# Two-block token mixer network with adaptive modulation and gated feed-forward layers

A Trainium2 kernel in Tile, and a series of changes to it. Each change is traced through the code, then its result is given.

The kernel streams weight panels from HBM in the order fixed by `plan_weights`. `weights` checks that order with an assertion, splits panels into high and low float32r parts, and loads ten, later four, plan entries ahead, mostly into three `raw` slots; `self.also` lists further DMAs that go with a plan entry. TensorE accumulates in two PSUM pools of four slots each, `pm` under tag `mm` and `pc` under tag `ch`, while ScalarE and VectorE apply gates, norms and scans. In `mixer1`, generators such as `gla`, `fill0` and `ada` are interleaved so that their instructions mix in the code. Tile's dependency tracking orders reads, writes and slot reuse, and `manual_schedule` blocks fix the order on the engines they name.

## The kernel

This version passes the check below. Parts that the changes do not touch are left out, as marked.

~~~python
from itertools import chain
import numpy as np
import concourse.bass as bass
from concourse import mybir
F32 = mybir.dt.float32
F32R = mybir.dt.float32r
I32 = mybir.dt.int32
AF = mybir.ActivationFunctionType
ALU = mybir.AluOpType
AX = mybir.AxisListType
PSUM = bass.MemoryType.PSUM
EPS = 1e-6
NEG = -(2.0 ** 127)
HD = 128 ** -0.5
WB = 6
def view(a, dims):
    return bass.AP(a.tensor, a.offset, [list(a.ap[0])] + [list(d) for d in dims])
def bcol(a, n):
    return view(a, [[0, n]])
VEC = {}
_n = 0
for _name, _w in (
# ... lines 23 to 28 left out
NV = _n
ROW = {"b_fox": 0, "dt": 8, "a_log": 12}
NR = 16
CST = {"eye": 0, "ones": 128, "fold": 256, "low": 272, "triu": 400, "lev": 528, "lev6": 976, "ind": 1104}
NC = 1104 + 64
# ... lines 34 to 55 left out
def run_steps(steps):
    for f in steps:
        f()
def interleave(main, fill, ratio=1.0):
    owed = 0.0
    alive = True
    for _ in main:
        owed += ratio
        while alive and owed >= 1.0:
            owed -= 1.0
            alive = next(fill, StopIteration) is not StopIteration
    for _ in fill:
        pass
class Net:
    def __init__(self, tc, A, out, dbg=None):
        self.tc, self.nc, self.A, self.out, self.dbg = tc, tc.nc, A, out, dbg or {}
# ... lines 72 to 74 left out
    def plan_weights(self):
        A, plan = self.A, []
        def add(key, ap, split=True):
            plan.append((key, ap, split))
        ada = iter(range(8, 24))
        self.ada_after = [0, 0, 0, 2, 2, 2, 2, 2, 1, 1, 1, 1, 0, 0]
        add(("ada", 0), A["w_ada"][0], False)
        for j, n in enumerate(self.ada_after):
            n += 2 * (j == 3)
            add(("in1", j), A["w_in1"][j])
            if j == 1:
                for i in range(1, 8):
                    add(("ada", i), A["w_ada"][i], False)
            for _ in range(n):
                i = next(ada)
                add(("ada", i), A["w_ada"][i], False)
        for j in range(4):
            add(("out1", j), A["w_out1"][j])
# ... lines 93 to 126 left out
    def _load(self):
        key, ap, _ = self.plan[self.loaded]
        n = ap.shape[1]
        t = self.place.pop(key)() if key in self.place else self.wraw.tile([128, n], F32, tag="raw", name="raw")
# ... lines 131 to 135 left out
    def _split(self):
# ... lines 137 to 140 left out
        if sp:
            raw = self.raw.pop(key)
            parts = []
            if key[0] == "in2s":
                both = self.whi.tile([128, 8, 2, 16], F32R, tag="hi", name="both")
# ... lines 146 to 148 left out
            for at in range(0, n, 1024):
# ... lines 150 to 152 left out
                if key in self.home:
                    hi, lo = (p.tile([128, 1024], F32R, tag=tag, name="wh") for p, tag in self.home[key][at // 1024])
                else:
                    hi = whi.tile([128, c.stop - at], F32R, tag="hi", name="hi")
                    lo = wlo.tile([128, c.stop - at], F32R, tag="lo", name="lo")
# ... lines 158 to 166 left out
        self.ready += 1
    def weights(self, key, look=1):
        assert self.plan[self.used][0] == key, (self.plan[self.used][0], key)
        self.used += 1
        while self.ready < min(self.used + look, len(self.plan)):
            self._split()
        while self.loaded < min(self.used + (10 if self.used < 8 else 4), len(self.plan)):
            self._load()
        return self.split.pop(key) if self.plan[self.used - 1][2] else self.raw.pop(key)
    def mm3(self, ps, wh, wl, xh, xl, start, stop):
        mm = self.nc.tensor.matmul
        mm(ps, wh, xh, start=start, stop=False)
        mm(ps, wl, xh, start=False, stop=False)
        mm(ps, wh, xl, start=False, stop=stop)
    @staticmethod
    def block(parts, i):
        c = slice(i % 8 * 128, i % 8 * 128 + 128)
        return [t[:, c] for t in parts[i // 8]]
    @staticmethod
    def rows_of(parts, k, cols):
        n = 1024 // cols
        c = slice(k % n * cols, k % n * cols + cols)
        return [t[:, c] for t in parts[k // n]]
    def product(self, ps, parts, b0, K, xh, xl, tok=slice(0, 256)):
        for k in range(K):
            wh, wl = self.block(parts, b0 + k)
            self.mm3(ps, wh, wl, xh[:, k, tok], xl[:, k, tok], k == 0, k == K - 1)
    def panel(self, key, xh, xl, look=1):
        parts = self.weights(key, look)
        ps = self.pm.tile([128, 2, 256], F32, tag="mm", name="ps")
# ... lines 197 to 199 left out
    def pair(self, i, cols=256):
        return [self.hp.tile([128, 8, cols], F32R, tag=f"h{i}{p}", name=f"h{i}{p}") for p in "hl"]
# ... lines 202 to 204 left out
    def two_wide(self, keys, xh, xl, n, mid):
        parts = [self.weights(key, 2 - i) for i, key in enumerate(keys)]
        ps = [[self.pm.tile([128, n], F32, tag="mm", name="psw") for _ in range(2)] for _ in keys]
# ... lines 208 to 219 left out
    def two_panels(self, keys, xh, xl, mid=None):
        parts = [self.weights(key, 2 - i) for i, key in enumerate(keys)]
        ps = [self.pm.tile([128, 2, 256], F32, tag="mm", name="ps") for _ in keys]
# ... lines 223 to 239 left out
    def tokens(self, parts, xh, xl, b):
        ps = self.pm.tile([128, 256], F32, tag="mm", name="psv")
# ... lines 242 to 246 left out
    def rsqrt(self, r, x, n):
        nc = self.nc
        c = r.shape[1]
        v, t = (self.small.tile([128, c], F32, tag=t, name=t) for t in ("rv", "rt"))
# ... lines 251 to 259 left out
    def table(self, func, after):
        t = self.small.tile([128, 1], F32, tag="tbl", name="tbl")
        self.nc.scalar.activation(t[:], after, func, bias=self.eps[:], scale=0.0)
    def token_sums(self, acc):
        st = self.pc.tile([128, 2], F32, tag="ch", name="st")
# ... lines 265 to 269 left out
    def rstd(self, acc, n):
        r = self.small.tile([128, 2], F32, tag="rstd", name="r")
        self.rsqrt(r[:], self.token_sums(acc)[:], n)
        return r
# ... lines 274 to 278 left out
    def keep(self, ps):
        t = self.small.tile([128, 256], F32, tag="bcs", name="bcs", bufs=1)
        self.nc.scalar.copy(t[:], ps[:])
        return t
    def spread(self, cols):
        nc = self.nc
        dg = self.small.tile([128, 256], F32, tag="diag", name="dg", bufs=1)
        for b in range(2):
            nc.vector.tensor_scalar(dg[:, b * 128 : b * 128 + 128], self.eye, cols[:, b : b + 1], None, ALU.mult)
        ps = self.pc.tile([128, 256], F32, tag="ch", name="bc")
        nc.tensor.matmul(ps[:], self.ones, dg[:], start=True, stop=True)
        return ps
    def square_add(self, acc, x, first, gain=1.0, pool=None):
# ... lines 292 to 294 left out
        else:
            sq = pool.tile([128, 256], F32, tag="w", name="sq", bufs=5) if pool else self.small.tile([128, 256], F32, tag="sq", name="sq")
# ... lines 297 to 301 left out
    def norm_split(self, x, bc, gain, hh, hl, shift=None, ks=range(8)):
        nc = self.nc
        for k in ks:
            h = self.small.tile([128, 256], F32, tag="h", name="h")
            nc.vector.scalar_tensor_tensor(h[:], x[:, k], gain[:, k : k + 1], bc[:], ALU.mult, ALU.mult)
            if shift is None:
                self.hilo(hh[:, k], hl[:, k], h[:])
            else:
                sh = shift[:, k : k + 1]
                nc.scalar.activation(hh[:, k], h[:], AF.Identity, bias=sh)
                nc.vector.scalar_tensor_tensor(hl[:, k], h[:], sh, hh[:, k].bitcast(F32), ALU.add, ALU.subtract)
    def build(self):
        tc, nc, A = self.tc, self.nc, self.A
        from contextlib import ExitStack
        with ExitStack() as es:
            pool = lambda name, bufs, **kw: es.enter_context(tc.tile_pool(name=name, bufs=bufs, **kw))
            self.cpool = pool("cst", 1)
            self.wraw, self.whi, self.wlo = pool("wraw", 3), pool("whi", 4), pool("wlo", 4)
            self.small = pool("small", 2)
            self.res = pool("res", 2)
            self.hp = pool("h", 1)
            self.extra = None
            self.pm, self.pc = pool("pm", 4, space=PSUM), pool("pc", 4, space=PSUM)
            self.plan_weights()
            x = self.res.tile([128, 8, 256], F32, tag="x", name="x")
            nc.sync.dma_start(x[:].rearrange("p k t -> p (k t)"), A["xT"])
            vec = self.cpool.tile([128, NV], F32, name="vec")
            first = VEC["norm_ffn"]
            nc.sync.dma_start(vec[:, 0:first], A["vec"][:, 0:first])
            self.V = lambda name, n, at=0: vec[:, VEC[name] + at : VEC[name] + at + n]
            cst = self.cpool.tile([128, NC], F32, name="cst")
            nc.sync.dma_start(cst[:, 0:272], A["cst"][:, 0:272])
            self.also["ada", 9] = [(vec[:, first:NV], A["vec"][:, first:NV]), (cst[:, 272:NC], A["cst"][:, 272:NC])]
            C = lambda name, n=128: cst[:, CST[name] : CST[name] + n]
            self.eye, self.ones, self.low, self.triu = C("eye"), C("ones"), C("low"), C("triu")
            self.ones_low = C("ones", 256)
            self.lev = lambda n: C("lev6") if n == 6 else cst[:, CST["lev"] + 64 * n : CST["lev"] + 64 * n + 64]
            self.eye_c = cst[:, CST["lev"] + 384 : CST["lev"] + 448]
            self.ind = cst[:, CST["ind"] : CST["ind"] + 64]
            self.fold = cst[:, CST["fold"] : CST["fold"] + 16]
            self.eps = self.cpool.tile([128, 1], F32, name="eps")
            nc.vector.memset(self.eps[:], EPS)
            self.rows = self.cpool.tile([128, NR], F32, name="rows")
            self.also["in1", 6] = [(self.rows[:], A["rows"])]
            self.mod = self.cpool.tile([128, 48], F32, name="mod")
            x1 = self.mixer1(x)
            x2 = self.ffn1(x1)
            x3 = self.mixer2(x2)
            with tc.tile_pool(name="ple", bufs=1) as P, tc.tile_pool(name="plew", bufs=2) as W2:
                p = P.tile([128, 2, 256], F32, name="p")
                nc.scalar.dma_start(p[:].rearrange("p k t -> p (k t)"), A["pT"])
                ph = P.tile([128, 2, 256], F32R, name="ph")
                pl = P.tile([128, 2, 256], F32R, name="pl")
# ... lines 355 to 357 left out
    def mixer1(self, x):
        tc, nc, A, V = self.tc, self.nc, self.A, self.V
        ctxp = tc.tile_pool(name="mix1", bufs=1)
        P = ctxp.__enter__()
        work = tc.tile_pool(name="mix1w", bufs=2)
        W2 = work.__enter__()
        ctx = []
        def ctx_tile():
            ctx.append(P.tile([128, 8, 256], F32, tag="ctx", name="ctx"))
            return ctx[0][:].rearrange("p k t -> p (k t)")
        self.also["in1", 3] = [(ctx_tile, A["ctxT"])]
        sgu = P.tile([128, 1024], F32, name="sgu")
        wsp = P.tile([128, 4, 128], F32, name="wsp")
        bsp = P.tile([1, 512], F32, name="bsp")
        bs = P.tile([33, 512], F32R, name="bs")
        nc.gpsimd.memset(bs[:].bitcast(F32), 0.0)
        one = P.tile([33, 128], F32R, name="one")
        nc.gpsimd.memset(one[:].bitcast(F32), 1.0)
        self.also["in1", 5] = [(sgu[:], A["sgu"]), (wsp[:].rearrange("p h q -> p (h q)"), A["w_sp"]), (bsp[:], A["b_sp"])]
        self.home["in1", 1] = [[(P, "gv"), (P, "ug")], [(P, "S"), (P, "f1")]]
        for k, tag in enumerate(("K", "Kc", "vt", "ctx")):
            self.place["ada", k] = lambda tag=tag: P.tile([128, 2048], F32, tag=tag, name="ada0")
        cs = P.tile([128, 8, 32], F32, name="cs")
        nc.vector.memset(cs[:], 0.0)
        self.table(AF.Silu, self.eps[:])
        def squares(t):
            acc = [self.small.tile([128, 256], F32, tag="acc", name="acc") for _ in range(2)]
            for k in range(8):
                self.square_add(acc[k % 2][:], t[:, k], k < 2, 1.0, W2)
            return acc
        def ada0(t):
            w = self.weights(("ada", t), t < 7) if t else w0
            ps = self.pc.tile([128, 256], F32, tag="ch", name="psa")
            for k in range(8):
                j = 32 * (k % 4)
                nc.tensor.matmul(ps[j : j + 32], cs[:, k], w[:, 256 * k : 256 * k + 256], start=k < 4, stop=k >= 4, tile_position=(0, j))
            r = W2.tile([128, 256], F32, tag="w", name="adar", bufs=5)
            nc.scalar.copy(r[:], ps[:])
            yield
            pt = self.pc.tile([128, 2, 2], F32, tag="ch", name="pta")
            for m in range(2):
                nc.tensor.matmul(pt[:, m], r[:, 128 * m : 128 * m + 128], self.fold[:, 0:2], start=True, stop=True)
            nc.vector.tensor_tensor(view(modc[:, 0, t : t + 1], [[16, 2], [8, 2]]), view(pt[:, 0, 0:1], [[1, 2], [2, 2]]),
                                    view(V("b_ada", 1, t), [[0, 2], [8, 2]]), ALU.add)
            a = view(A1[:, 0, t : t + 1], [[8, 2]])
            nc.vector.scalar_tensor_tensor(a, view(modc[:, 0, 8 + t : 9 + t], [[16, 2]]), 1.0, bcol(V("norm_mix", 1, t), 2), ALU.add, ALU.mult)
        def ada(g):
            ps = (self.pc if g == 1 else self.pm).tile([128, 512], F32, tag="ch" if g == 1 else "mm", name="psa")
            for k in range(8):
                w = self.weights(("ada", 8 * g + k))
                for j in range(4):
                    nc.tensor.matmul(ps[32 * j : 32 * j + 32], cs[:, k], w[:, 512 * j : 512 * j + 512],
                                     start=k == 0, stop=k == 7, tile_position=(0, 32 * j))
                if k < 7:
                    yield
            r = W2.tile([128, 512], F32, tag="w", name="adar", bufs=5)
            nc.scalar.copy(r[:], ps[:])
            pt = self.pc.tile([128, 4, 4], F32, tag="ch", name="pta")
            for m in range(4):
                nc.tensor.matmul(pt[:, m], r[:, 128 * m : 128 * m + 128], view(self.eye, [[32, 4]]), start=True, stop=True)
            nc.vector.tensor_tensor(self.mod[:, 16 * g : 16 * g + 16].rearrange("p (j m) -> p m j", j=4), pt[:],
                                    V("b_ada", 16, 16 * g).rearrange("p (j m) -> p m j", j=4), ALU.add)
            yield
        modc = P.tile([128, 2, 16], F32, name="modc")
        A1 = P.tile([128, 2, 8], F32, name="A1")
        hh, hl = self.pair(0)
        hc, lc = self.pair(1)
        def gate_tiles():
            return [self.pm.tile([128, 512], F32, tag="mm", name="psf") for _ in range(2)]
        def gates(j):
            parts = self.weights(("in1", j))
            tiles = gate_tiles()
            for c, h, l in ((slice(0, 256), hh, hl), (slice(256, 512), hc, lc)):
                for m in range(2):
                    self.product(tiles[m][:, c], parts, 8 * m, 8, h, l)
            gated(j, tiles)
        def two_gates(js):
            parts, tiles = [], []
            for j in js:
                parts.append(self.weights(("in1", j)))
                tiles.append(gate_tiles())
                for m in range(2):
                    self.product(tiles[-1][m][:, 0:256], parts[-1], 8 * m, 8, hh, hl)
                    yield
            def row_block(i, m, k):
                wh, wl = self.block(parts[i], 8 * m + k)
                self.mm3(tiles[i][m][:, 256:512], wh, wl, hc[:, k], lc[:, k], k == 0, k == 7)
            for k in range(5):
                for i in range(2):
                    for m in range(2):
                        row_block(i, m, k)
            for i in range(2):
                for m in range(2):
                    for k in range(5, 8):
                        row_block(i, m, k)
                gated(js[i], tiles[i])
                yield
        def gated(j, tiles):
            g, d = divmod(j - 2, 2)
            f = fs[g]
            for m, ps in enumerate(tiles):
                at = (2 * g + m) * 256
                c = slice(at, at + 256)
                nc.scalar.activation(f[:, d, m * 256 : m * 256 + 256], ps[:, 0:256], AF.Sigmoid)
                nc.scalar.activation(K[:, d, c], ps[:, 0:256], AF.Sigmoid, scale=-1.0)
                fc = W2.tile([128, 256], F32, tag="fc", name="fc")
                nc.scalar.activation(fc[:], ps[:, 256:512], AF.Sigmoid)
                nc.scalar.activation(Kc[:, d, c], ps[:, 256:512], AF.Sigmoid, scale=-1.0)
                if d == 0:
                    rev = view(fc[:, 255:256], [[-1, 256]])
                    nc.vector.tensor_tensor_scan(rev, rev, rev, 1.0, ALU.mult, ALU.min)
                    nc.vector.tensor_tensor(Kc[:, d, at : at + 255], Kc[:, d, at : at + 255], fc[:, 1:256], ALU.mult)
                else:
                    nc.vector.tensor_tensor_scan(fc[:], fc[:], fc[:], 1.0, ALU.mult, ALU.min)
                    nc.vector.tensor_tensor(Kc[:, d, at + 1 : at + 256], Kc[:, d, at + 1 : at + 256], fc[:, 0:255], ALU.mult)
        def queries(g, ps):
            sg = W2.tile([128, 2, 256], F32, tag="w", name="sg", bufs=5)
            nc.scalar.activation(sg[:], ps[:], AF.Sigmoid)
            q = qt[:, g * 512 : g * 512 + 512]
            nc.vector.scalar_tensor_tensor(q, ps[:].rearrange("p a b -> p (a b)"), HD,
                                           sg[:].rearrange("p a b -> p (a b)"), ALU.mult, ALU.mult)
        def values(j, dst, blocks, func):
            parts = self.weights(("in1", j))
            half = (j % 2) * 256
            for b in range(blocks):
                ps = self.tokens(parts, hh, hl, b) if b < 2 else self.tokens(parts, hc, lc, b - 2)
                nc.scalar.activation(dst[:, b, half : half + 256], ps[:], func)
        def gla(g):
            at = g * 512
            f = fs[g]
            q = qt[:, at : at + 512]
            sg = S[:, 4 * g : 4 * g + 4]
            mul = lambda o, a, b: nc.vector.tensor_tensor(o, a, b, ALU.mult)
            ksum = W2.tile([128, 512], F32, tag="w", name="ksum", bufs=5)
            nc.vector.tensor_tensor(ksum[:], K[:, 0, at : at + 512], K[:, 1, at : at + 512], ALU.add)
            ps = self.pc.tile([128, 4, 128], F32, tag="ch", name="pss")
            for i in range(4):
                c = slice(i * 128, i * 128 + 128)
                nc.tensor.matmul(ps[:, i], ksum[:, c], q[:, c], start=True, stop=True)
            mul(sg, ps[:], view(self.eye, [[0, 4], [1, 128]]))
            mul(Q[:, 0, at : at + 512], q, f[:, 1])
            mul(Q[:, 1, at : at + 512], q, f[:, 0])
            yield
            tot = [f[:, 0], f[:, 1]]
            for n in range(8):
                B = 1 << n
                nb = 512 // (2 * B)
                kx = W2.tile([128, 512], F32, tag="w", name="kx", bufs=5)
                nc.scalar.copy(view(kx[:, 0:1], [[2 * B, nb], [B, 2], [1, B]]),
                               view(K[:, 0, at : at + 1], [[2 * B, nb], [1024 + B, 2], [1, B]]))
                ps = self.pc.tile([128, 4, 128], F32, tag="ch", name="pss")
                for i in range(4):
                    if n < 7:
                        qa = view(Q[:, 0, at + 128 * i : at + 128 * i + 1], [[2 * B, 64 // B], [1024 + B, 2], [1, B]])
                    elif i % 2 == 0:
                        qa = Q[:, 1, at + 128 * i + 128 : at + 128 * i + 256]
                    else:
                        qa = Q[:, 0, at + 128 * i - 128 : at + 128 * i]
                    nc.tensor.matmul(ps[:, i], kx[:, i * 128 : i * 128 + 128], qa, start=True, stop=True)
                if n < 6:
                    for r in (slice(0, 64), slice(64, 128)):
                        nc.vector.copy_predicated(sg[r, :, r], view(self.lev(n)[r], [[0, 4], [1, 64]]).bitcast(I32), ps[r, :, r])
                elif n == 6:
                    nc.vector.copy_predicated(sg, view(self.lev(6), [[0, 4], [1, 128]]).bitcast(I32), ps[:])
                else:
                    nc.scalar.copy(Sx[g], ps[:])
                two = lambda a, second: view(a[:, (B if second else 0) : (B if second else 0) + 1], [[2 * B, nb], [1, B]])
                one = lambda a, second: view(a[:, (1 if second else 0) : (1 if second else 0) + 1], [[2, nb], [0, B]])
                qf, qb = Q[:, 1, at : at + 512], Q[:, 0, at : at + 512]
                kf, kb = K[:, 0, at : at + 512], K[:, 1, at : at + 512]
                mul(two(qf, 1), two(qf, 1), one(tot[0], 0))
                mul(two(qb, 0), two(qb, 0), one(tot[1], 1))
                if n < 7:
                    mul(two(kf, 0), two(kf, 0), one(tot[0], 1))
                    mul(two(kb, 1), two(kb, 1), one(tot[1], 0))
                    new = []
                    for d in range(2):
                        t = W2.tile([128, nb], F32, tag=f"tot{n}", name="tot")
                        mul(t[:], view(tot[d][:, 0:1], [[2, nb]]), view(tot[d][:, 1:2], [[2, nb]]))
                        new.append(t[:])
                    tot = new
                yield
        self.head_sums = {}
        def outputs(g):
            st = self.pc.tile([128, 2, 2], F32, tag="ch", name="ost")
            for h in (2 * g, 2 * g + 1):
                at = h * 256
                sc = W2.tile([128, 2, 256], F32, tag="w", name="sc", bufs=5)
                ps = self.pc.tile([128, 2, 256], F32, tag="ch", name="psc")
# ... lines 547 to 552 left out
                po = self.pc.tile([128, 256], F32, tag="ch", name="po")
# ... lines 554 to 560 left out
                sq = self.small.tile([128, 256], F32, tag="sq", name="sq")
# ... lines 562 to 566 left out
        def heads(g):
            st = self.head_sums[g]
            r = self.small.tile([128, 4], F32, tag="rstd4", name="r4")
# ... lines 570 to 577 left out
        def zgates(j):
            g = j - 12
            ps = self.panel(("in1", j), hh, hl)
            sg = W2.tile([128, 2, 256], F32, tag="w", name="sg", bufs=5)
# ... lines 582 to 588 left out
        def spatial():
            self.hilo(bs[0:1], bs[32:33], bsp[:])
            for b in range(2):
                st = W2.tile([128, 4, 6], F32, tag="bst", name="bst")
                mv = W2.tile([128, 4, 2], F32, tag="bmv", name="bmv")
# ... lines 594 to 597 left out
                rs = W2.tile([128, 4], F32, tag="brs", name="brs")
                nc.scalar.activation(rs[:], mv[:, :, 1], AF.Sqrt, bias=self.eps[:])
                nc.vector.reciprocal(rs[:], rs[:])
                y = W2.tile([128, 512], F32, tag="w", name="lny", bufs=5)
# ... lines 602 to 607 left out
                ps = self.pc.tile([128, 4, 128], F32, tag="ch", name="psz")
# ... lines 609 to 611 left out
                om = W2.tile([128, 4, 128], F32, tag="w", name="om", bufs=5)
# ... lines 613 to 615 left out
                yield
        def more(j):
            for _ in range(self.ada_after[j]):
                next(later)
        def fill():
            for j in (8, 9):
                values(j, gv, 2, AF.Gelu)
                more(j)
                yield
            for j in (10, 11):
                ugates(j)
                more(j)
                yield
            sp = spatial()
            for j in (12, 13):
                for _ in range(2):
                    next(sp, None)
                zgates(j)
                yield
        def fill0():
            for j in (4, 5):
                gates(j)
                more(j)
                yield
            for j in (6, 7):
                values(j, vt, 4, AF.Copy)
                more(j)
                yield
        def main1():
            o = outputs(0)
            for i, _ in enumerate(gla(1)):
                if i % 4 == 1:
                    next(o, None)
                yield
            yield from o
            yield from outputs(1)
        EN = mybir.EngineType
        mods = [ada0(t) for t in range(8)]
        pq = [self.pm.tile([128, 2, 256], F32, tag="mm", name="ps") for _ in range(2)]
        def row_block(k, j):
            for m in range(2):
                wh, wl = self.block(parts[j], 8 * m + k)
                self.mm3(pq[j][:, m], wh, wl, hh[:, k], hl[:, k], k == 0 and m == 0, k == 7 and m == 1)
        with tc.manual_schedule(engines={EN.PE, EN.Activation, EN.DVE}):
            warm = W2.tile([128, 256], F32, tag="w", name="warm", bufs=5)
            nc.vector.memset(warm[:], 0.0)
            def busy(n):
                ps = self.pc.tile([128, 256], F32, tag="ch", name="psw")
                for _ in range(n):
                    nc.tensor.matmul(ps[:], warm[:, 0:128], warm[:], start=True, stop=True)
            busy(8)
            acc = squares(x)
            nc.scalar.activation(cs[:, :, 0], V("c", 8), AF.Silu)
            nc.scalar.activation(cs[:, :, 1], V("c_ctx", 8), AF.Silu)
            r = self.rstd(acc, 1024)
            self.put_off = []
            w0 = self.weights(("ada", 0), 3)
            (h0, l0), (h1, l1), (h2, l2), (h3, l3) = self.put_off
            self.put_off = None
            parts = [self.weights(("in1", j), 2 - j) for j in range(2)]
            h0()
            next(mods[0])
# ... lines 678 to 683 left out
            l1()
            row_block(0, 0)
            next(mods[1])
            h2()
            l2()
            h3()
            l3()
            row_block(0, 1)
        with tc.manual_schedule(engines={EN.PE}):
            steps = [[("m", 1), ("m", 2), ("m", 2), ("m", 3), ("x", 1)]]
            for n in range(4, 8):
                steps.append([("m", n - 1), ("m", n), ("x", n - 2)])
            steps.append([("m", 7), ("x", 6), ("x", 7)])
            for kind, k in chain(*steps):
                if kind == "m":
                    next(mods[k], None)
                else:
                    self.norm_split(x, bcx, A1[:, 0], hh, hl, modc[:, 0, 0:8], [k])
                    for j in range(2):
                        row_block(k, j)
        self.dump("modc", modc[:])
        fs = [P.tile([128, 2, 512], F32, tag=f"f{g}", name="f") for g in range(2)]
        K = P.tile([128, 2, 1024], F32, tag="K", name="K")
        Kc = P.tile([128, 2, 1024], F32, tag="Kc", name="Kc")
        Q = P.tile([128, 2, 1024], F32, tag="ctx", name="Q")
        qt = P.tile([128, 1024], F32, tag="qt", name="qt")
        vt = P.tile([128, 4, 512], F32, tag="vt", name="vt")
        gv = P.tile([128, 2, 512], F32, tag="gv", name="gv")
        ug = P.tile([128, 4, 256], F32, tag="ug", name="ug")
        S = P.tile([128, 8, 128], F32, tag="S", name="S")
        Sx, oT = [], []
        for g in range(2):
            so = P.tile([128, 8, 128], F32, tag=f"f{g}", name="so")
            Sx.append(so[:, 0:4])
            oT.append(so[:, 4:8].rearrange("p (h b) t -> p h (b t)", h=2))
        sz = P.tile([128, 4, 256], F32, tag="qt", name="sz")
        for g in range(2):
            queries(g, pq[g])
        later = chain(ada(1), ada(2))
        with tc.manual_schedule(engines={EN.PE}):
            first = two_gates((2, 3))
            next(first)
            next(first)
            acc = squares(ctx[0])
            next(first)
            r = self.rstd(acc, 1024)
            next(first)
            self.norm_split(ctx[0], self.keep(self.spread(r)), A1[:, 1], hc, lc, modc[:, 1, 0:8])
            next(later)
            next(later)
            for _ in first:
                pass
            more(3)
# ... lines 737 to 741 left out
        x1 = self.res.tile([128, 8, 256], F32, tag="x", name="x1")
        acc = self.small.tile([128, 256], F32, tag="acc", name="acc", bufs=2)
        A2 = self.small.tile([128, 8], F32, tag="A2", name="A2", bufs=1)
# ... lines 745 to 762 left out
    def head_norm(self, o, s, hh, hl):
        nc = self.nc
        st = self.pc.tile([4, 256], F32, tag="ch", name="hst")
        for h in range(4):
            sq = self.small.tile([128, 256], F32, tag="sq", name="sq")
            nc.scalar.activation(sq[:], o[h], AF.Square)
            nc.tensor.matmul(st[:], self.ind[:, 15 - h : 19 - h], sq[:], start=h == 0, stop=h == 3)
        r = self.small.tile([4, 256], F32, tag="hrs", name="hrs", bufs=1)
# ... lines 771 to 776 left out
        for h in range(4):
            bc = self.pc.tile([128, 256], F32, tag="ch", name="hbc")
            nc.tensor.matmul(bc[:], bcol(self.pick[:, h : h + 1], 128), self.rr[:], start=True, stop=True)
            t = self.small.tile([128, 256], F32, tag="h", name="h")
            nc.vector.tensor_tensor(t[:], o[h], bc[:], ALU.mult)
            self.hilo(hh[:, h], hl[:, h], t[:])
    def ffn1(self, x1):
        tc, nc, V = self.tc, self.nc, self.V
        x2 = self.res.tile([128, 8, 256], F32, tag="x", name="x2")
        with (tc.tile_pool(name="ffn1", bufs=1) as P, tc.tile_pool(name="ffn1w", bufs=2) as W2,
              tc.tile_pool(name="ffn1h", bufs=4) as xhi, tc.tile_pool(name="ffn1l", bufs=4) as xlo):
            self.extra = ("up1",), xhi, xlo
            ah = P.tile([128, 22, 256], F32R, name="ah")
            al = P.tile([128, 22, 256], F32R, name="al")
            def gated(j, a, g, ba=None):
                g = g.rearrange("p (r c) -> p r c", r=4)
                acc = W2.tile([128, 4, 64], F32, tag="cacc", name="cacc")
                w = lambda i: V("conv_w", 1, 9 * j + i)
                nc.scalar.activation(acc[:], g, AF.Identity, bias=V("conv_b", 1, j), scale=w(4))
                for dy in (-1, 0, 1):
                    for dx in (-1, 0, 1):
                        if dx == 0 and dy == 0:
                            continue
                        r0, r1 = max(0, -dy), min(4, 4 - dy)
                        c0, c1 = max(0, -dx), min(64, 64 - dx)
                        o = acc[:, r0:r1, c0:c1]
                        nc.vector.scalar_tensor_tensor(o, g[:, r0 + dy : r1 + dy, c0 + dx : c1 + dx],
                                                       w((dy + 1) * 3 + dx + 1), o, ALU.mult, ALU.add)
                nc.scalar.activation(acc[:], acc[:], AF.Gelu)
                t = W2.tile([128, 256], F32, tag="prod", name="prod")
                u = acc[:].rearrange("p r c -> p (r c)")
                if ba is None:
                    nc.vector.tensor_tensor(t[:], a, u, ALU.mult)
                else:
                    nc.vector.scalar_tensor_tensor(t[:], a, ba, u, ALU.add, ALU.mult)
                self.hilo(ah[:, j], al[:, j], t[:], nc.gpsimd)
# ... lines 813 to 819 left out
            for j in range(2):
                ag = []
                for m in range(2):
                    b = W2.tile([128, 1], F32, tag="shb", name="shb", bufs=4)
                    nc.vector.tensor_copy(b[:], ps[j][m][:, 256:257])
                    t = W2.tile([128, 256], F32, tag=f"ag{m}", name="ag", bufs=1)
# ... lines 826 to 832 left out
            acc = [self.small.tile([128, 256], F32, tag="acc", name="acc", bufs=2) for _ in range(2)]
            gain = self.small.tile([128, 8], F32, tag="A2", name="gain2", bufs=1)
# ... lines 835 to 845 left out
    def between(self, x2):
        nc, V = self.nc, self.V
        r, r2, v1, v2, t = (self.small.tile([128, 2], F32, tag=t, name=t) for t in ("rstd", "rstd2", "rv", "rv2", "rt"))
# ... lines 849 to 854 left out
        xb = self.res.tile([128, 8, 256], F32, tag="x", name="xb")
        def finish():
            t = self.small.tile([128, 2], F32, tag="rt", name="rt")
# ... lines 858 to 863 left out
    def down(self, key, ah, al):
        parts = None
        for m in range(8):
            ps = self.pm.tile([128, 256], F32, tag="mm", name="psd")
# ... lines 868 to 874 left out
    def mixer2(self, x2):
        tc, nc, A, V = self.tc, self.nc, self.A, self.V
        rows = self.rows
        ctxp = tc.tile_pool(name="mix2", bufs=1)
        P = ctxp.__enter__()
        work = tc.tile_pool(name="mix2w", bufs=2)
# ... lines 881 to 887 left out
        qk = P.tile([128, 8, 256], F32, name="qk")
        self.rr = P.tile([48, 256], F32R, name="rr")
        nc.vector.memset(self.rr[:].bitcast(F32), 0.0)
        sel = P.tile([48, 8, 2, 64], F32R, tag="X", name="sel")
        nc.vector.tensor_scalar(sel[:, 0:4].rearrange("p a b c -> p (a b) c"), view(self.fold[0:48, 0:1], [[1, 8], [0, 64]]), 0.125, None, ALU.mult)
        nc.vector.tensor_copy(sel[:, 4:8].rearrange("p a b c -> p (a b) c"), view(self.fold[0:48, 8:9], [[1, 8], [0, 64]]))
        self.pick = P.tile([48, 8], F32R, name="pick")
        nc.vector.tensor_copy(self.pick[:], self.fold[0:48, 0:8])
        eye_r = P.tile([128, 128], F32R, name="eye_r")
        nc.vector.tensor_copy(eye_r[:], self.eye)
        neg = P.tile([128, 128], F32R, name="neg")
        nc.vector.tensor_tensor(neg[:], self.triu, self.eye, ALU.subtract)
        nc.vector.tensor_scalar(neg[:], neg[:].bitcast(F32), NEG, None, ALU.mult)
        st = self.pc.tile([16, 256], F32, tag="ch", name="fst")
        for j, ps in chain([first], qk_panels):
            mul(qk[:, 2 * j : 2 * j + 2], ps[:], view(both[:], [[0, 2], [1, 256]]))
            for m in range(2):
                i = 2 * j + m
                sq = self.small.tile([128, 256], F32, tag="sq", name="sq")
# ... lines 907 to 910 left out
        ps = self.pm.tile([32, 256], F32, tag="mm", name="pss")
# ... lines 912 to 914 left out
        fs = W2.tile([32, 256], F32, tag="w", name="fs", bufs=WB)
        nc.scalar.copy(fs[:], ps[:])
        pt = self.pm.tile([128, 2, 16], F32, tag="mm", name="pst")
        for b in range(2):
            nc.tensor.matmul(pt[:, b], fs[:, b * 128 : b * 128 + 128], self.fold[0:32], start=True, stop=True)
        y = P.tile([128, 2, 12], F32, name="y")
        beta = P.tile([128, 2, 4], F32, name="beta")
# ... lines 922 to 925 left out
        e = W2.tile([128, 24], F32, tag="e", name="e")
# ... lines 927 to 929 left out
        ea = W2.tile([128, 4], F32, tag="ea", name="ea")
        nc.scalar.activation(ea[:], rows[:, ROW["a_log"] : ROW["a_log"] + 4], AF.Exp)
        d = W2.tile([128, 24], F32, tag="d", name="d")
        nc.vector.tensor_scalar(d[:], e[:], 2.0, None, ALU.add)
        nc.vector.reciprocal(d[:], d[:])
        z = W2.tile([128, 24], F32, tag="z", name="z")
        mul(z[:], e[:], d[:])
        z2 = W2.tile([128, 24], F32, tag="z2", name="z2")
        mul(z2[:], z[:], z[:])
        s = W2.tile([128, 24], F32, tag="s", name="s")
# ... lines 940 to 945 left out
        lg = P.tile([128, 2, 12], F32, name="lg")
# ... lines 947 to 949 left out
        cq = P.tile([128, 256], F32, name="cq")
        ck = P.tile([128, 256], F32R, name="ck")
        pf = self.pc.tile([8, 256], F32, tag="ch", name="pf")
# ... lines 953 to 963 left out
        r = W2.tile([16, 256], F32, tag="w", name="frs", bufs=WB)
# ... lines 965 to 967 left out
        for i in range(8):
            b = self.pc.tile([128, 256], F32, tag="ch", name="fbc")
# ... lines 970 to 972 left out
        vt = P.tile([128, 2, 512], F32, name="vt")
# ... lines 974 to 983 left out
        dq = P.tile([128, 12, 256], F32, tag="dq", name="dq")
        dst_ = self.pc.tile([8, 256], F32, tag="ch", name="dst")
        def dn_proj(j):
            ps = self.panel(("in2", j), hh, hl)
            for m in range(2):
                i = 2 * (j - 6) + m
                conv(dq[:, i], ps[:, m], lambda n: V("dn_conv", 1, 4 * i + n), 4)
                sg = W2.tile([128, 256], F32, tag="w", name="sgd", bufs=WB)
                nc.scalar.activation(sg[:], dq[:, i], AF.Sigmoid)
                mul(dq[:, i], dq[:, i], sg[:])
                if i < 8:
                    sq = self.small.tile([128, 256], F32, tag="sq", name="sq")
# ... lines 996 to 999 left out
        r = W2.tile([8, 256], F32, tag="w", name="drs", bufs=WB)
# ... lines 1001 to 1003 left out
        for i in range(8):
            b = self.pc.tile([128, 256], F32, tag="ch", name="dbc")
# ... lines 1006 to 1009 left out
        def branch_tiles(n):
            return [t[:, 4 * n : 4 * n + 4] for t in ys]
        def fox():
# ... lines 1013 to 1015 left out
            def scores(h):
# ... lines 1017 to 1019 left out
                qa = W2.tile([128, 256], F32R, tag="w", name="qa", bufs=WB)
                nc.vector.tensor_scalar(qa[:], cq[:], self.fold[:, h : h + 1], None, ALU.mult)
                ps = self.pc.tile([128, 384], F32, tag="ch", name="fps")
# ... lines 1023 to 1027 left out
                mx = W2.tile([128, 2], F32, tag="mx", name="mx")
                pr = W2.tile([128, 384], F32, tag="w", name="pr", bufs=WB)
                sm = W2.tile([128, 2], F32, tag="sm", name="sm")
# ... lines 1031 to 1039 left out
            def turn(h):
                pr = soft.pop(h)
                pT = self.pc.tile([128, 384], F32, tag="ch", name="pT")
# ... lines 1043 to 1045 left out
                turned[h] = W2.tile([128, 384], F32, tag="w", name="pq", bufs=WB)
                nc.scalar.copy(turned[h][:], pT[:])
            def outs(h):
                pq = turned.pop(h)
                rw = slice(64 * (h % 2), 64 * (h % 2) + 64)
                if h % 2 == 0:
                    done["py"] = self.pc.tile([128, 256], F32, tag="ch", name="py")
# ... lines 1053 to 1067 left out
        AT = P.tile([128, 8, 128], F32, name="AT")
        Sc = P.tile([128, 4, 128], F32, name="Sc")
        PT = P.tile([128, 4, 384], F32, name="PT")
        XA = P.tile([128, 8, 128], F32, tag="X", name="X")
        X, A6 = XA[:, :, 0:64], XA[0:64, :, 64:128]
        XT = P.tile([128, 8, 128], F32, name="XT")
        nc.gpsimd.memset(XT[:], 0.0)
        vd = P.tile([128, 8, 128], F32, name="vd")
        dz = P.tile([128, 4, 256], F32, name="dz")
        mm = nc.tensor.matmul
        def delta_scores(h):
            q, k = dq[:, h], dq[:, 4 + h]
            tg = W2.tile([128, 2, 128], F32, tag="w", name="tg", bufs=WB)
            for b in range(2):
                nc.vector.tensor_scalar(tg[:, b], self.triu, lg[:, b, 8 + h : 9 + h], None, ALU.mult)
            ps = self.pc.tile([128, 384], F32, tag="ch", name="dps")
# ... lines 1084 to 1087 left out
            E = W2.tile([128, 384], F32, tag="w", name="E", bufs=WB)
# ... lines 1089 to 1091 left out
            pk = self.pc.tile([128, 384], F32, tag="ch", name="pk")
# ... lines 1093 to 1100 left out
            pq = self.pc.tile([128, 384], F32, tag="ch", name="pq")
# ... lines 1102 to 1104 left out
            pv = self.pc.tile([128, 2, 128], F32, tag="ch", name="pv")
# ... lines 1106 to 1108 left out
        def delta_inverse(g, Yf, XTc):
# ... lines 1110 to 1113 left out
            bank = lambda name: self.pc.tile([128, 4, 64], F32, tag="ch", name=name)
# ... lines 1115 to 1117 left out
            for n in range(6):
# ... lines 1119 to 1121 left out
                Y = W2.tile([128, 4, 64], F32, tag="w", name="Y", bufs=WB)
# ... lines 1123 to 1146 left out
            Y = W2.tile([128, 4, 64], F32, tag="w", name="Y", bufs=WB)
# ... lines 1148 to 1154 left out
        def delta_out(U, od):
            ps = lambda: self.pc.tile([128, 4, 128], F32, tag="ch", name="pu")
# ... lines 1157 to 1170 left out
            for h in range(4):
                po = self.pc.tile([128, 256], F32, tag="ch", name="dpo")
# ... lines 1173 to 1175 left out
        def delta():
# ... lines 1177 to 1179 left out
            late = P.tile([128, 16, 128], F32, tag="dq", name="late")
# ... lines 1181 to 1197 left out
        sc = P.tile([128, 8, 256], F32, tag="sc", name="scbc")
        mgt = []
        def branch(t):
            yh, yl = done[("sc", "fox", "dn")[t]]
            if t == 0:
                mgt.append(P.tile([128, 8, 256], F32, tag="sc", name="mg"))
# ... lines 1204 to 1207 left out
            for half in range(2):
# ... lines 1209 to 1213 left out
                for pr in range(2):
                    ps = self.pm.tile([128, 2, 256], F32, tag="mm", name="psb")
# ... lines 1216 to 1222 left out
                    else:
                        u = W2.tile([128, 2, 256], F32, tag="w", name="mgt", bufs=WB)
# ... lines 1225 to 1229 left out
        def gate(j, to):
            ps = self.panel(("in2", j), hh, hl)
            g = P.tile([128, 2, 256], F32, tag="gate", name="gate", bufs=4)
# ... lines 1233 to 1235 left out
        def fill():
            yh, yl = done["sc"] = branch_tiles(0)
            for j in range(12, 16):
                ps = self.panel(("in2", j), hh, hl)
                nc.scalar.copy(sc[:, 2 * (j - 12) : 2 * (j - 12) + 2], ps[:])
                yield
            for j in (16, 17):
                ps = self.panel(("in2", j), hh, hl)
                for m in range(2):
                    i = 2 * (j - 16) + m
                    t = W2.tile([128, 256], F32, tag="w", name="sct", bufs=WB)
                    mul(t[:], ps[:, m], sc[:, 4 + i])
                    u = W2.tile([128, 256], F32, tag="w", name="scu", bufs=WB)
                    conv(u[:], t[:], lambda n: V("sc_conv", 1, 3 * i + n), 3)
                    mul(u[:], u[:], sc[:, i])
                    self.hilo(yh[:, i], yl[:, i], u[:])
                yield
            for j in (18, 19):
                ps = self.panel(("in2", j), hh, hl)
                sg = W2.tile([128, 2, 256], F32, tag="w", name="sg", bufs=WB)
                nc.scalar.activation(sg[:], ps[:], AF.Sigmoid)
                for m in range(2):
                    i = 2 * (j - 18) + m
                    nc.vector.scalar_tensor_tensor(dz[:, i], ps[:, m], V("dn_gain", 1), sg[:, m], ALU.mult, ALU.mult)
                yield
            yield from branch(0)
            assert done["fox_done"]
            yield from branch(1)
            done["gates"] = []
            for j in range(28, 32):
                yield from gate(j, done["gates"])
# ... lines 1267 to 1280 left out
        x3 = self.res.tile([128, 8, 256], F32, tag="x", name="x3")
        acc = self.small.tile([128, 256], F32, tag="acc", name="acc", bufs=2)
# ... lines 1283 to 1296 left out
    def ffn2(self, x3):
        tc, nc, V = self.tc, self.nc, self.V
        x4 = self.res.tile([128, 8, 256], F32, tag="x", name="x4")
        with (tc.tile_pool(name="ffn2", bufs=1) as P, tc.tile_pool(name="ffn2w", bufs=2) as W2):
            ah = P.tile([128, 22, 256], F32R, name="ah")
            al = P.tile([128, 22, 256], F32R, name="al")
            def gated(j, ps):
                u = W2.tile([128, 2, 256], F32, tag="cu", name="cu")
                for m in range(2):
                    w = lambda i: V("ffn_conv", 1, 3 * (22 * m + j) + i)
                    nc.scalar.activation(u[:, m], ps[:, m], AF.Copy, scale=w(2))
                    for i, s in ((1, 1), (0, 2)):
                        nc.vector.scalar_tensor_tensor(u[:, m, s:256], ps[:, m, 0 : 256 - s], w(i), u[:, m, s:256], ALU.mult, ALU.add)
                sg = W2.tile([128, 256], F32, tag="sgf", name="sgf")
                nc.scalar.activation(sg[:], u[:, 0], AF.Silu)
                t = W2.tile([128, 256], F32, tag="prod", name="prod")
                nc.vector.tensor_tensor(t[:], u[:, 1], sg[:], ALU.mult)
                self.hilo(ah[:, j], al[:, j], t[:])
# ... lines 1315 to 1322 left out
            for j in range(3):
                t = W2.tile([128, 2, 256], F32, tag="up", name="up", bufs=1)
# ... lines 1325 to 1328 left out
            acc = self.small.tile([128, 256], F32, tag="acc", name="acc", bufs=2)
# ... lines 1330 to 1339 left out
    def ple(self, x4, P, W2, ph, pl):
        tc, nc, A, V = self.tc, self.nc, self.A, self.V
        pw = P.tile([128, 8, 256], F32, name="pw")
        parts = self.weights(("ple", 0), 2)
        for j in range(4):
            ps = self.pm.tile([128, 2, 256], F32, tag="mm", name="psp")
# ... lines 1346 to 1349 left out
        for j, ps in self.panels("pg", 4, *self.g):
            s = slice(2 * j, 2 * j + 2)
            t = W2.tile([128, 2, 256], F32, tag="sgp", name="sgp")
# ... lines 1353 to 1359 left out
    def fm(v):
        return v.reshape(-1, 128).T
# ... lines 1362 to 1371 left out
    def down(w):
        return w.reshape(22, 128, 8, 128).transpose(2, 0, 1, 3).reshape(11, 16, 128, 128).transpose(0, 2, 1, 3).reshape(11, 128, -1)
# ... lines 1374 to 1416 left out
def kernel(**inputs):
# ... lines 1418 to 1422 left out
    aps = {k: nc.dram_tensor(k, v.shape, mybir.dt.from_np(v.dtype), kind="ExternalInput").ap() for k, v in arrays.items()}
    out = nc.dram_tensor("outT", (128, 4, 2, 256), F32, kind="ExternalOutput").ap()
# ... lines 1425 to 1429 left out
~~~

## The check

Each version is built for the chip and then run in the instruction-level simulator with its race detector on. The run must end, and the outputs must be finite and agree with the reference within bounds. A version can fail by a data race (a PSUM bank conflict among them), a semaphore race, a deadlock, NaN or inf, wrong values, a read of memory that it has not written, or a refusal by the build. The simulator fills memory that was never written with NaN and refuses most reads of bytes that still belong to an earlier tile. Tile gives a tile its slot at its first write; tiles of one tag take their slots in the order in which the code first writes them, while other ready work may be reordered; a deadlock over slots is found when the kernel is built.

## Change 1, to the kernel above

~~~diff
--- before.py
+++ after.py
@@ -365,7 +365,7 @@
         def ctx_tile():
             ctx.append(P.tile([128, 8, 256], F32, tag="ctx", name="ctx"))
             return ctx[0][:].rearrange("p k t -> p (k t)")
-        self.also["in1", 3] = [(ctx_tile, A["ctxT"])]
+        self.also["in1", 2] = [(ctx_tile, A["ctxT"])]
         sgu = P.tile([128, 1024], F32, name="sgu")
         wsp = P.tile([128, 4, 128], F32, name="wsp")
         bsp = P.tile([1, 512], F32, name="bsp")
~~~

The change attaches the DMA that loads `ctx` to the load of `("in1", 2)` instead of `("in1", 3)`, one plan entry earlier. Two things are to be checked: whether the `("ada", 3)` tile under tag `ctx` can be read to its end without waiting on any load issued behind the `ctx` DMA, and whether the entry under `("in1", 2)` in `self.also` is the only one for that key.

`self.place["ada", k]` puts `("ada", 3)` into `P`, a pool with one buffer per tag, under tag `ctx`. `ctx_tile` allocates under the same tag, so the `ctx` DMA waits until the matmuls of `ada0(3)` have read their weights. In the plan `("ada", 0)` has index 0, `("in1", 0)` and `("in1", 1)` have 1 and 2, `("ada", 1)` to `("ada", 7)` have 3 to 9, and `("in1", 2)` has 10. The printed PE order in front of `mods[3]` holds `mods[0]` to `mods[2]` and the two row blocks, which use indices 0 to 4; `mods[3]` uses index 5. Nothing in front of the release needs index 10 or later, so the wait ends.

The printed keys of `self.also` are `("ada", 9)`, `("in1", 6)`, `("in1", 2)` and `("in1", 5)`: four assignments to four keys. The `ctx` list replaces nothing. `self.weights(("ada", 0), 3)` sets `used` to 1 and loads until `loaded` is 11, so `ctx[0]` exists before `squares(ctx[0])`.

Verdict: it passes the check.

Result: the version passed the check.

## Change 2, on top of change 1

~~~diff
--- before.py
+++ after.py
@@ -77,10 +77,9 @@
         def add(key, ap, split=True):
             plan.append((key, ap, split))
         ada = iter(range(8, 24))
-        self.ada_after = [0, 0, 0, 2, 2, 2, 2, 2, 1, 1, 1, 1, 0, 0]
+        self.ada_after = [0, 0, 0, 4, 2, 2, 2, 2, 1, 1, 1, 1, 0, 0]
         add(("ada", 0), A["w_ada"][0], False)
         for j, n in enumerate(self.ada_after):
-            n += 2 * (j == 3)
             add(("in1", j), A["w_in1"][j])
             if j == 1:
                 for i in range(1, 8):
@@ -402,7 +401,7 @@
             a = view(A1[:, 0, t : t + 1], [[8, 2]])
             nc.vector.scalar_tensor_tensor(a, view(modc[:, 0, 8 + t : 9 + t], [[16, 2]]), 1.0, bcol(V("norm_mix", 1, t), 2), ALU.add, ALU.mult)
         def ada(g):
-            ps = (self.pc if g == 1 else self.pm).tile([128, 512], F32, tag="ch" if g == 1 else "mm", name="psa")
+            ps = self.pm.tile([128, 512], F32, tag="mm", name="psa")
             for k in range(8):
                 w = self.weights(("ada", 8 * g + k))
                 for j in range(4):
@@ -422,39 +421,15 @@
         A1 = P.tile([128, 2, 8], F32, name="A1")
         hh, hl = self.pair(0)
         hc, lc = self.pair(1)
-        def gate_tiles():
-            return [self.pm.tile([128, 512], F32, tag="mm", name="psf") for _ in range(2)]
         def gates(j):
+            g, d = divmod(j - 2, 2)
+            f = fs[g]
             parts = self.weights(("in1", j))
-            tiles = gate_tiles()
+            tiles = [self.pm.tile([128, 512], F32, tag="mm", name="psf") for _ in range(2)]
             for c, h, l in ((slice(0, 256), hh, hl), (slice(256, 512), hc, lc)):
                 for m in range(2):
                     self.product(tiles[m][:, c], parts, 8 * m, 8, h, l)
-            gated(j, tiles)
-        def two_gates(js):
-            parts, tiles = [], []
-            for j in js:
-                parts.append(self.weights(("in1", j)))
-                tiles.append(gate_tiles())
-                for m in range(2):
-                    self.product(tiles[-1][m][:, 0:256], parts[-1], 8 * m, 8, hh, hl)
-                    yield
-            def row_block(i, m, k):
-                wh, wl = self.block(parts[i], 8 * m + k)
-                self.mm3(tiles[i][m][:, 256:512], wh, wl, hc[:, k], lc[:, k], k == 0, k == 7)
-            for k in range(5):
-                for i in range(2):
-                    for m in range(2):
-                        row_block(i, m, k)
-            for i in range(2):
-                for m in range(2):
-                    for k in range(5, 8):
-                        row_block(i, m, k)
-                gated(js[i], tiles[i])
-                yield
-        def gated(j, tiles):
-            g, d = divmod(j - 2, 2)
-            f = fs[g]
+                yield
             for m, ps in enumerate(tiles):
                 at = (2 * g + m) * 256
                 c = slice(at, at + 256)
@@ -634,7 +609,8 @@
                 yield
         def fill0():
             for j in (4, 5):
-                gates(j)
+                for _ in gates(j):
+                    pass
                 more(j)
                 yield
             for j in (6, 7):
@@ -719,21 +695,15 @@
         sz = P.tile([128, 4, 256], F32, tag="qt", name="sz")
         for g in range(2):
             queries(g, pq[g])
+        self.norm_split(ctx[0], self.keep(self.spread(self.rstd(squares(ctx[0]), 1024))), A1[:, 1], hc, lc, modc[:, 1, 0:8])
         later = chain(ada(1), ada(2))
-        with tc.manual_schedule(engines={EN.PE}):
-            first = two_gates((2, 3))
-            next(first)
-            next(first)
-            acc = squares(ctx[0])
-            next(first)
-            r = self.rstd(acc, 1024)
-            next(first)
-            self.norm_split(ctx[0], self.keep(self.spread(r)), A1[:, 1], hc, lc, modc[:, 1, 0:8])
-            next(later)
-            next(later)
-            for _ in first:
+        first = [gates(2), gates(3)]
+        for g in first:
+            next(g)
+        for j in (2, 3):
+            for _ in first[j - 2]:
                 pass
-            more(3)
+            more(j)
         interleave(gla(0), fill0(), 0.6)
         interleave(main1(), fill(), 0.4)
         for g in range(2):
~~~

The change replaces `two_gates` and its fixed PE order with two `gates` generators, normalises `ctx` before them, and accumulates `ada(1)` in `pm`. Two things are to be checked: whether the `weights` calls of `gates` and `later` follow the order of `plan_weights`, and whether the four `mm` slots suffice while `psa` of `ada(1)` stays open across `gates` calls.

`self.ada_after[3]` is now 4 and the line `n += 2 * (j == 3)` is gone, so `("ada", 8)` to `("ada", 11)` still follow `("in1", 3)`, and the entries sum to 16, which exhausts `range(8, 24)`. Each `gates` generator calls `weights` once, before its first yield. The two `next(g)` calls take `("in1", 2)` and `("in1", 3)`, `more(2)` takes nothing, and `more(3)` takes four `ada` entries. `fill0` then takes `("in1", 4)` and two more. The order is that of the plan.

`queries` frees the slots of `pq`, and `gates(2)` and `gates(3)` fill the four `mm` slots. The first write of `psa` comes in `more(3)`, behind all products and sigmoids of both. No PE order is fixed here, and those products and sigmoids need `hh`, `hl`, `hc`, `lc` and the two panels but nothing from `ada(1)`, so a `psf` is released to `psa`. Three slots remain, and a `gates` call needs two. `ada(1)` has eight steps, 4 + 2 + 2, so it ends in `more(5)`, in front of `values(6, ...)`.

Verdict: it passes the check.

Result: the version passed the check.

## Change 3, to the kernel above

~~~diff
--- before.py
+++ after.py
@@ -402,7 +402,7 @@
             a = view(A1[:, 0, t : t + 1], [[8, 2]])
             nc.vector.scalar_tensor_tensor(a, view(modc[:, 0, 8 + t : 9 + t], [[16, 2]]), 1.0, bcol(V("norm_mix", 1, t), 2), ALU.add, ALU.mult)
         def ada(g):
-            ps = (self.pc if g == 1 else self.pm).tile([128, 512], F32, tag="ch" if g == 1 else "mm", name="psa")
+            ps = self.pm.tile([128, 512], F32, tag="mm", name="psa")
             for k in range(8):
                 w = self.weights(("ada", 8 * g + k))
                 for j in range(4):
~~~

The change takes the accumulator `psa` of `ada(1)` from `pm` under tag `mm` instead of `pc` under tag `ch`. Two things are to be checked: whether an `mm` slot is free for `psa` where the fixed PE order places its first matmul among those of `two_gates`, and whether `fill0` finds enough `mm` slots while `psa` remains open.

`two_gates((2, 3))` opens two `psf` tiles for `("in1", 2)` and two for `("in1", 3)`, and its first four yields fill only columns 0:256 of each. That makes four tiles of tag `mm`, and `pm` has four slots. Two `next(later)` calls follow inside `manual_schedule(engines={EN.PE})`. Only `for _ in first` behind them issues `row_block` into columns 256:512, which `gated` reads.

The first matmul of `ada(1)` is the first write of `psa` and asks for a fifth slot. The Trainium skill ("TensorE: Matmul & The Clock Gate") states that matmuls start and complete in program order. So `psa` waits for a `psf` slot, the slot waits for `gated`, `gated` waits for `row_block`, and `row_block` stands behind `psa` on PE. The circle is closed.

The loads stall with it: `("ada", 8)`, `("ada", 9)` and `("ada", 10)` hold the three `raw` slots unread, and the load of `("ada", 11)` waits for one. `fill0` lies behind this point and is never reached.

Verdict: it deadlocks.

Result: the version deadlocked.

~~~text
DeadlockException: Deadlock detected!
Tile psa_708 (needed by I-709, InstMatmult from kernel.py::409) is waiting for a slot of tag 'mm' of pool 'pm' (bufs=4); all of that tag's slots are held by psf_533, psf_534, psf_605, psf_606.
Tile raw_299 (needed by I-300, InstDMACopy from kernel.py::131) is waiting for a slot of tag 'raw' (without tag= or offset=, a tile's tag is its name) of pool 'wraw' (bufs=3); all of that tag's slots are held by raw_204, raw_248, raw_281.
If the tiles on a line above must be live at the same time, raise bufs= for their tag or give some of them another tag.
  line 1425, in kernel: with _tile.TileContext(nc) as tc:
~~~

## Change 4, on top of change 2

~~~diff
--- before.py
+++ after.py
@@ -330,7 +330,7 @@
             self.V = lambda name, n, at=0: vec[:, VEC[name] + at : VEC[name] + at + n]
             cst = self.cpool.tile([128, NC], F32, name="cst")
             nc.sync.dma_start(cst[:, 0:272], A["cst"][:, 0:272])
-            self.also["ada", 9] = [(vec[:, first:NV], A["vec"][:, first:NV]), (cst[:, 272:NC], A["cst"][:, 272:NC])]
+            self.also["in1", 3] = [(vec[:, first:NV], A["vec"][:, first:NV]), (cst[:, 272:NC], A["cst"][:, 272:NC])]
             C = lambda name, n=128: cst[:, CST[name] : CST[name] + n]
             self.eye, self.ones, self.low, self.triu = C("eye"), C("ones"), C("low"), C("triu")
             self.ones_low = C("ones", 256)
~~~

The change moves the loads of the remaining `vec` and `cst` columns from the `("ada", 9)` entry of `self.also` to `("in1", 3)`. Two things are to be checked: whether that entry still lists both slices when `_load` reaches `("in1", 3)`, and whether every reader of those columns comes after their DMAs in the code.

`build` assigns `self.also["in1", 3]` the two slices `vec[:, first:NV]` and `cst[:, 272:NC]`, and then `self.also["in1", 6]`. `mixer1`, called afterwards, assigns `self.also["in1", 2]` for `ctx` in the version it starts from, and `self.also["in1", 5]`. These are four different keys with one printed assignment each, so the list under `("in1", 3)` stays whole until `_load` takes it.

`("in1", 3)` has plan index 11. `self.weights(("in1", j), 2 - j)` with `j` at 0 sets `used` to 2 and loads until `loaded` is 12, so both DMAs are written there. The old key `("ada", 9)` has index 13, which is loaded two `weights` calls later, at `("ada", 1)`. The DMAs only move forward, so a reader behind the old place is behind the new one. The predicate columns of `self.lev(n)`, from 528 up, are read in `gla`, far behind both. `vec` and `cst` are never replaced in `cpool`, so these DMAs wait for no slot.

Verdict: it passes the check.

Result: the version passed the check.

## Change 5, on top of change 2

~~~diff
--- before.py
+++ after.py
@@ -330,7 +330,7 @@
             self.V = lambda name, n, at=0: vec[:, VEC[name] + at : VEC[name] + at + n]
             cst = self.cpool.tile([128, NC], F32, name="cst")
             nc.sync.dma_start(cst[:, 0:272], A["cst"][:, 0:272])
-            self.also["ada", 9] = [(vec[:, first:NV], A["vec"][:, first:NV]), (cst[:, 272:NC], A["cst"][:, 272:NC])]
+            self.also["in1", 3] = [(vec[:, first:NV], A["vec"][:, first:NV]), (cst[:, 272:NC], A["cst"][:, 272:NC])]
             C = lambda name, n=128: cst[:, CST[name] : CST[name] + n]
             self.eye, self.ones, self.low, self.triu = C("eye"), C("ones"), C("low"), C("triu")
             self.ones_low = C("ones", 256)
@@ -401,7 +401,7 @@
             a = view(A1[:, 0, t : t + 1], [[8, 2]])
             nc.vector.scalar_tensor_tensor(a, view(modc[:, 0, 8 + t : 9 + t], [[16, 2]]), 1.0, bcol(V("norm_mix", 1, t), 2), ALU.add, ALU.mult)
         def ada(g):
-            ps = self.pm.tile([128, 512], F32, tag="mm", name="psa")
+            ps = (self.pc if g == 1 else self.pm).tile([128, 512], F32, tag="ch" if g == 1 else "mm", name="psa")
             for k in range(8):
                 w = self.weights(("ada", 8 * g + k))
                 for j in range(4):
~~~

The change attaches the remaining `vec` and `cst` loads to `("in1", 3)` and takes `psa` of `ada(1)` from `pc` under tag `ch`. Two things are to be checked: whether `gla(0)` and `ada(1)` can both proceed on the four `ch` slots while `psa` is open, and whether the `("in1", 3)` entry of `self.also` keeps both slices until `_load` reads it.

`more(3)` runs four of the eight steps of `ada(1)`, and `psa` then holds one of the four `ch` slots. In `interleave(gla(0), fill0(), 0.6)` the value `owed` reaches 1.2 at the second yield of `gla(0)` and 1.4 at the fourth, so `more(4)` and `more(5)` run there and finish steps 5 to 8. Up to that yield `gla(0)` writes four `pss` tiles on three slots. The fourth takes a slot freed by a reader such as `mul(sg, ps[:], ...)`. Those readers and matmuls use `K`, `Q`, `qt`, `f` and constants, none of which comes from `ada(1)`. The matmuls into `psa` read only `cs` and weights, and `nc.scalar.copy(r[:], ps[:])` frees `psa`; `pta`, also under `ch`, is written behind that copy. The tiles of `gates` are in `pm`. No wait closes a circle.

`self.also["in1", 3]` is assigned in `build`. In the version it starts from, `mixer1` writes `("in1", 2)` and `("in1", 5)`, so both slices are still listed when `_load` reaches plan index 11.

Verdict: it passes the check.

Result: the version passed the check.

## Change 6, to the kernel above

~~~diff
--- before.py
+++ after.py
@@ -331,7 +331,7 @@
             self.V = lambda name, n, at=0: vec[:, VEC[name] + at : VEC[name] + at + n]
             cst = self.cpool.tile([128, NC], F32, name="cst")
             nc.sync.dma_start(cst[:, 0:272], A["cst"][:, 0:272])
-            self.also["ada", 9] = [(vec[:, first:NV], A["vec"][:, first:NV]), (cst[:, 272:NC], A["cst"][:, 272:NC])]
+            self.also["in1", 3] = [(vec[:, first:NV], A["vec"][:, first:NV]), (cst[:, 272:NC], A["cst"][:, 272:NC])]
             C = lambda name, n=128: cst[:, CST[name] : CST[name] + n]
             self.eye, self.ones, self.low, self.triu = C("eye"), C("ones"), C("low"), C("triu")
             self.ones_low = C("ones", 256)
~~~

The change registers the loads of the remaining `vec` and `cst` columns under `("in1", 3)` in `self.also` instead of `("ada", 9)`. Two things are to be checked: whether those columns are written before their first readers, and whether `self.also["in1", 3]` holds every DMA meant for that key when `_load` reads it.

`build` loads `cst[:, 0:272]` directly, and `NC` is 1168. The remaining 896 columns, and `vec[:, first:NV]`, now depend on the list under `("in1", 3)` alone, since `("ada", 9)` no longer has one. The first printed reader of those columns of `cst` is `gla(0)` at `n` equal to 0: `copy_predicated` takes its predicate from `self.lev(0)`, columns 528 to 591 of `cst`. That read needs the DMA of `cst[:, 272:NC]`.

`build` assigns `self.also["in1", 3]` first and calls `self.mixer1(x)` later. There the line `self.also["in1", 3] = [(ctx_tile, A["ctxT"])]` assigns the same key again, which replaces the list and does not extend it. The first `weights` call comes only after this. When `_load` reaches `("in1", 3)` at plan index 11, the list holds the `ctx` DMA and nothing else.

Columns 272 to 1167 of `cst` are therefore never written. The reader in `gla(0)` has no writer to wait for and reads unwritten memory; on a chip the predicate would be whatever SBUF held. `vec[:, first:NV]` is lost by the same assignment.

Verdict: it reads memory that it has not written, or goes out of bounds.

Result: the version read memory that it had not written, or went out of bounds.

~~~text
RuntimeError: Attempt to read data for sbuf tensor cst_86 (id: 8) accessed memory that's uninitialized
~~~

## Change 7, on top of change 2

~~~diff
--- before.py
+++ after.py
@@ -77,9 +77,10 @@
         def add(key, ap, split=True):
             plan.append((key, ap, split))
         ada = iter(range(8, 24))
-        self.ada_after = [0, 0, 0, 4, 2, 2, 2, 2, 1, 1, 1, 1, 0, 0]
+        self.ada_after = [0, 0, 0, 2, 2, 2, 2, 2, 1, 1, 1, 1, 0, 0]
         add(("ada", 0), A["w_ada"][0], False)
         for j, n in enumerate(self.ada_after):
+            n += 2 * (j == 3)
             add(("in1", j), A["w_in1"][j])
             if j == 1:
                 for i in range(1, 8):
@@ -330,7 +331,7 @@
             self.V = lambda name, n, at=0: vec[:, VEC[name] + at : VEC[name] + at + n]
             cst = self.cpool.tile([128, NC], F32, name="cst")
             nc.sync.dma_start(cst[:, 0:272], A["cst"][:, 0:272])
-            self.also["ada", 9] = [(vec[:, first:NV], A["vec"][:, first:NV]), (cst[:, 272:NC], A["cst"][:, 272:NC])]
+            self.also["in1", 3] = [(vec[:, first:NV], A["vec"][:, first:NV]), (cst[:, 272:NC], A["cst"][:, 272:NC])]
             C = lambda name, n=128: cst[:, CST[name] : CST[name] + n]
             self.eye, self.ones, self.low, self.triu = C("eye"), C("ones"), C("low"), C("triu")
             self.ones_low = C("ones", 256)
@@ -401,7 +402,7 @@
             a = view(A1[:, 0, t : t + 1], [[8, 2]])
             nc.vector.scalar_tensor_tensor(a, view(modc[:, 0, 8 + t : 9 + t], [[16, 2]]), 1.0, bcol(V("norm_mix", 1, t), 2), ALU.add, ALU.mult)
         def ada(g):
-            ps = self.pm.tile([128, 512], F32, tag="mm", name="psa")
+            ps = (self.pc if g == 1 else self.pm).tile([128, 512], F32, tag="ch" if g == 1 else "mm", name="psa")
             for k in range(8):
                 w = self.weights(("ada", 8 * g + k))
                 for j in range(4):
@@ -695,15 +696,18 @@
         sz = P.tile([128, 4, 256], F32, tag="qt", name="sz")
         for g in range(2):
             queries(g, pq[g])
-        self.norm_split(ctx[0], self.keep(self.spread(self.rstd(squares(ctx[0]), 1024))), A1[:, 1], hc, lc, modc[:, 1, 0:8])
         later = chain(ada(1), ada(2))
-        first = [gates(2), gates(3)]
-        for g in first:
-            next(g)
-        for j in (2, 3):
-            for _ in first[j - 2]:
-                pass
-            more(j)
+        with tc.manual_schedule(engines={EN.PE}):
+            first = [gates(2), gates(3)]
+            next(first[0])
+            r = self.rstd(squares(ctx[0]), 1024)
+            next(first[1])
+            self.norm_split(ctx[0], self.keep(self.spread(r)), A1[:, 1], hc, lc, modc[:, 1, 0:8])
+            for g in first:
+                next(later)
+                next(later)
+                for _ in g:
+                    pass
         interleave(gla(0), fill0(), 0.6)
         interleave(main1(), fill(), 0.4)
         for g in range(2):
~~~

The change fixes the PE order of `gates(2)`, `gates(3)`, the `ctx` normalisation and four steps of `later`, moves `psa` of `ada(1)` to `pc`, attaches late constants to `("in1", 3)` and rewrites `ada_after`. Two things are to be checked: whether the plan's `ada` entries match the `next(later)` and `more` calls, and whether each PSUM tile can get its slot in that PE order.

`self.ada_after[3]` is 2 and `n += 2 * (j == 3)` adds 2, so the plan puts `("ada", 8)` to `("ada", 11)` behind `("in1", 3)`. The new block calls `next(first[0])`, `next(first[1])` and then four `next(later)`, and `more(3)` is gone: `("in1", 2)`, `("in1", 3)` and four `ada` entries in plan order. `more(4)` to `more(11)` take 2, 2, 2, 2, 1, 1, 1 and 1, which reaches 16.

On PE the order is two `psf`, the sums of `ctx`, two `psf`, `spread`, two steps of `psa`, the rest of `gates(2)`, two steps, the rest of `gates(3)`. The four `psf` tiles fill the four `mm` slots once `queries` has read `pq`. `psa` lies in `pc`, next to `st` and `bc`, at most three of four `ch` slots, so its first matmul needs no `psf` released.

The late constants stand under `("in1", 3)` and `ctx` under `("in1", 2)`, so neither list replaces the other, and index 11 is loaded in front of the old index 13.

Verdict: it passes the check.

Result: the version passed the check.

## Change 8, on top of change 2

~~~diff
--- before.py
+++ after.py
@@ -330,7 +330,7 @@
             self.V = lambda name, n, at=0: vec[:, VEC[name] + at : VEC[name] + at + n]
             cst = self.cpool.tile([128, NC], F32, name="cst")
             nc.sync.dma_start(cst[:, 0:272], A["cst"][:, 0:272])
-            self.also["ada", 9] = [(vec[:, first:NV], A["vec"][:, first:NV]), (cst[:, 272:NC], A["cst"][:, 272:NC])]
+            self.also["in1", 3] = [(vec[:, first:NV], A["vec"][:, first:NV]), (cst[:, 272:NC], A["cst"][:, 272:NC])]
             C = lambda name, n=128: cst[:, CST[name] : CST[name] + n]
             self.eye, self.ones, self.low, self.triu = C("eye"), C("ones"), C("low"), C("triu")
             self.ones_low = C("ones", 256)
@@ -695,15 +695,18 @@
         sz = P.tile([128, 4, 256], F32, tag="qt", name="sz")
         for g in range(2):
             queries(g, pq[g])
-        self.norm_split(ctx[0], self.keep(self.spread(self.rstd(squares(ctx[0]), 1024))), A1[:, 1], hc, lc, modc[:, 1, 0:8])
         later = chain(ada(1), ada(2))
-        first = [gates(2), gates(3)]
-        for g in first:
-            next(g)
-        for j in (2, 3):
-            for _ in first[j - 2]:
-                pass
-            more(j)
+        with tc.manual_schedule(engines={EN.PE}):
+            first = [gates(2), gates(3)]
+            next(first[0])
+            r = self.rstd(squares(ctx[0]), 1024)
+            next(first[1])
+            self.norm_split(ctx[0], self.keep(self.spread(r)), A1[:, 1], hc, lc, modc[:, 1, 0:8])
+            for g in first:
+                next(later)
+                next(later)
+                for _ in g:
+                    pass
         interleave(gla(0), fill0(), 0.6)
         interleave(main1(), fill(), 0.4)
         for g in range(2):
~~~

The change fixes the PE order of `gates(2)`, `gates(3)`, the `ctx` normalisation and four steps of `later`, and attaches the remaining `vec` and `cst` loads to `("in1", 3)`. Two things are to be checked: whether the four steps of `later` consume the `ada` weights in plan order, and whether `psa` of `ada(1)` can get an `mm` slot at its place in the PE order.

The block calls `next(first[0])` and `next(first[1])`, which take `("in1", 2)` and `("in1", 3)`, plan indices 10 and 11. The loop `for g in first` then calls `next(later)` four times and takes `("ada", 8)` to `("ada", 11)`, indices 12 to 15, the four that `self.ada_after[3]` put there. The assertion in `weights` holds.

Each `gates` generator stops at its first yield with two `psf` tiles whose columns 256:512 are still to be written. Both stand there when the first `next(later)` comes, so four `psf` tiles hold the four `mm` slots. `psa` is allocated in `pm` under the same tag, and its first matmul needs a fifth slot. On the fixed PE order that matmul stands in front of the `hc` products of `gates(2)`. `psa` waits for a `psf`, the `psf` waits for the sigmoids, the sigmoids wait for those products, and the products wait behind `psa`.

`("ada", 8)`, `("ada", 9)` and `("ada", 10)` stay unread in the three `raw` slots, and the load of `("ada", 11)` waits too.

Verdict: it deadlocks.

Result: the version deadlocked.

~~~text
DeadlockException: Deadlock detected!
Tile raw_299 (needed by I-300, InstDMACopy from kernel.py::130) is waiting for a slot of tag 'raw' (without tag= or offset=, a tile's tag is its name) of pool 'wraw' (bufs=3); all of that tag's slots are held by raw_206, raw_250, raw_281.
Tile psa_708 (needed by I-709, InstMatmult from kernel.py::408) is waiting for a slot of tag 'mm' of pool 'pm' (bufs=4); all of that tag's slots are held by psf_533, psf_534, psf_619, psf_620.
If the tiles on a line above must be live at the same time, raise bufs= for their tag or give some of them another tag.
  line 1398, in kernel: with _tile.TileContext(nc) as tc:
~~~
